# A change to a kernel

A Trainium2 kernel in raw Bass. Each change is traced through the code before it is run; then its result is given, and at the end why.

## The inputs

From the reference program:

~~~python
D_MODEL = 1024
BATCH = 1
SEQ = 256
DEPTH = 2
DEC_BATCH = 8
DEC_SEQ = 8
PAST_LEN = 1024
PAGE_SIZE = 128
N_MIXERS = 2
N_GDN_LAYERS = (DEPTH + 1) // 2
N_NSA_LAYERS = DEPTH // 2
RMS_EPS = 1e-6
GDN_QK_HEADS = 8
GDN_V_HEADS = 16
GDN_DK = 128
GDN_DV = 128
GDN_QK_DIM = GDN_QK_HEADS * GDN_DK
GDN_V_DIM = GDN_V_HEADS * GDN_DV
GDN_CONV_CH = 2 * GDN_QK_DIM + GDN_V_DIM
GDN_CONV_W = 4
GDN_CHUNK = 64
GDN_PROJ = GDN_CONV_CH + GDN_V_DIM + 2 * GDN_V_HEADS
NSA_HEADS = 16
NSA_KV_GROUPS = 4
NSA_GROUP_SIZE = NSA_HEADS // NSA_KV_GROUPS
NSA_DH = 64
NSA_Q_DIM = NSA_HEADS * NSA_DH
NSA_KV_DIM = NSA_KV_GROUPS * NSA_DH
NSA_N_KV = 6
NSA_N_GATES = 3
NSA_PROJ = NSA_Q_DIM + NSA_N_KV * NSA_KV_DIM + NSA_N_GATES * NSA_HEADS
CMP_STRIDE = 16
CMP_LEN = 2 * CMP_STRIDE
CMP_HIDDEN = 256
SEL_BLOCK = 64
SEL_TOPN = 8
WINDOW = 512
NSA_Q_BLOCK = 64
NEG_INF = -1e30
FORCE_SCORE = 1e9
D_FF = 2816
FFN_CONV_W = 3
kernel_name = "hybrid_gdn_nsa_convffn_step"
~~~

The reference program's inputs, by name, type and shape:

~~~text
x_prompt: float32 [1, 256, 1024]
x_sample: float32 [8, 8, 1024]
cache_nsa_kv: float32 [1, 80, 128, 4, 4, 64]
cache_nsa_win: float32 [1, 8, 512, 2, 4, 64]
state_gdn_s: float32 [1, 8, 16, 128, 128]
state_gdn_conv: float32 [1, 8, 3, 4096]
state_ffn_conv: float32 [2, 8, 2, 2816]
page_table: int32 [8, 8]
gdn_norm: float32 [1, 1024]
gdn_w_in: float32 [1, 1024, 6176]
gdn_conv_w: float32 [1, 4, 4096]
gdn_a_log: float32 [1, 16]
gdn_dt_bias: float32 [1, 16]
gdn_out_norm: float32 [1, 128]
gdn_w_out: float32 [1, 2048, 1024]
nsa_norm: float32 [1, 1024]
nsa_w_in: float32 [1, 1024, 2608]
nsa_cmp_pe: float32 [1, 2, 32, 64]
nsa_cmp_w1: float32 [1, 2, 32, 64, 256]
nsa_cmp_w2: float32 [1, 2, 256, 64]
nsa_w_out: float32 [1, 1024, 1024]
ffn_norm: float32 [2, 1024]
ffn_w_up: float32 [2, 1024, 5632]
ffn_conv_w: float32 [2, 3, 2816]
ffn_w_down: float32 [2, 2816, 1024]
final_norm: float32 [1024]
~~~

## The kernel

This version passes the check below. Parts that the changes do not touch are left out, as marked.

~~~python
from contextlib import ExitStack
import numpy as np
import concourse.bass as bass
from concourse import mybir
ALU = mybir.AluOpType
ACT = mybir.ActivationFunctionType
F32 = mybir.dt.float32
F32R = mybir.dt.float32r
I32 = mybir.dt.int32
AX = mybir.AxisListType
P = 128
D = 1024
# ... lines 13 to 15 left out
T = TP + TS
EPS = 1e-6
QKH, VH, DK = 8, 16, 128
# ... lines 19 to 23 left out
FF = 2816
# ... lines 25 to 61 left out
def constants():
    parts, where, at = [], {}, 0
# ... lines 64 to 75 left out
    pad = lambda a: np.concatenate([a, np.zeros((P - a.shape[0], a.shape[1]))])
# ... lines 77 to 84 left out
    low = [((t[:, None] >> k) % 2 == 1) & ((t[None, :] >> k) == (t[:, None] >> k) - 1) for k in range(7)]
# ... lines 86 to 135 left out
        self.sem, self.order, self.at, self.first = sem, order, 0, len(order) if lag else 1 if loop else 0
        self.index = {name: n for n, name in enumerate(order)}
        assert len(self.index) == len(order)
    def step(self, name):
        assert self.order[self.at] == name, (name, self.order[self.at])
        self.at = (self.at + 1) % len(self.order)
        return 1
    def count(self, name, it=0):
        return it * len(self.order) + self.index[name] + 1 + self.first
    def all_before(self, it, extra=0):
        return it * len(self.order) + extra + self.first
class Space:
    def __init__(self, low, high, cut, size):
        self.low, self.high, self.cut, self.size, self.at = low, high, cut, size, 0
    def take(self, *dims, parts=P, off=None):
        n = int(np.prod(dims))
        if off is None:
            off = self.at
            self.at += n
        assert off + n <= self.size and (off >= self.cut or off + n <= self.cut), (off, n)
        ap = self.high[0:parts, off - self.cut:off - self.cut + n] if off >= self.cut else self.low[0:parts, off:off + n]
        return shaped(ap, dims)
# ... lines 158 to 164 left out
def build(nc, ins, outs, where, base_cols):
    ctx = ExitStack()
    with ctx:
        def sem(name):
            return ctx.enter_context(nc.semaphore(name))
        def steps(name, order, loop=False, lag=False):
            return Steps(sem(name), order, loop, lag)
# ... lines 172 to 177 left out
        space = Space(sbuf_low, sbuf_high, cut, size)
        def rounded(name, ap):
            at = ap.offset + (cut if ap.tensor.name == sbuf_high.name else 0)
            dims = ap.shape[1:]
            n = int(np.prod(dims))
            twin = nc.alloc_sbuf_tensor_at(name, [P, n], F32R, offset=sbuf_at + 4 * at, align_bytes=4)
            return shaped(twin[:, 0:n], dims)
        tables = space.take(base_cols)
        def const(name, parts=P):
            at, n = where[name]
            return tables[0:parts, at:at + n]
        ident, ones = const("ident"), const("ones")
# ... lines 190 to 241 left out
        space.at = phase
# ... lines 243 to 248 left out
        for tb, rows in ((0, P), (1, P), (2, TS)):
# ... lines 250 to 274 left out
        def pe_start(pe):
# ... lines 276 to 287 left out
            pe.matmul(psum[:, SUM_BANK, 0:T], ones, rinv, start=True, stop=True).then_inc(pe_steps.sem, pe_steps.step("sum"))
# ... lines 289 to 299 left out
        def copy_turn(eng, n):
            pitch, dst, items, rows = turns[n]
# ... lines 302 to 328 left out
        def dve_start(dve):
# ... lines 330 to 336 left out
            def add_squares(c):
                sq = hT[:, :, CHUNKS[c]]
                dve.wait_ge(act_steps.sem, act_steps.count(f"square{c}"))
                dve.tensor_tensor(sq[:, 0:4], sq[:, 0:4], sq[:, 4:8], ALU.add).then_inc(dve_steps.sem, dve_steps.step(f"half{c}"))
                dve.wait_ge(dve_steps.sem, dve_steps.count(f"half{c}"))
                dve.tensor_tensor(sq[:, 0:2], sq[:, 0:2], sq[:, 2:4], ALU.add).then_inc(dve_steps.sem, dve_steps.step(f"quarter{c}"))
                dve.wait_ge(dve_steps.sem, dve_steps.count(f"quarter{c}"))
                dve.tensor_tensor(rinv[:, CHUNKS[c]], sq[:, 0, :], sq[:, 1, :], ALU.add).then_inc(dve_steps.sem, dve_steps.step(f"tile{c}"))
# ... lines 345 to 356 left out
            for k in range(KD + 1):
# ... lines 358 to 360 left out
                if k:
                    dve.wait_ge(x_hi, SPLITS["gdn_in"][0] + k)
                    dve.scalar_tensor_tensor(out=g_low_rounded(k - 1), in0=g_low(k - 1), scalar=1.0, in1=hT_rounded[:, k - 1, :],
                                             op0=ALU.mult, op1=ALU.subtract).then_inc(x_lo, 1)
            low_part(dve, "gdn_in", 1, KD * 2)
        class NormAhead:
# ... lines 367 to 381 left out
            def add(self, dve, k):
# ... lines 383 to 385 left out
                dve.tensor_tensor(rinv, rinv, conv_y[k % 2][:, 0:T], ALU.add).then_inc(self.dve_steps.sem, self.dve_steps.step(f"added{k}"))
# ... lines 387 to 390 left out
            def dve_tile(self, dve, k):
                dve.wait_ge(x_hi, SPLITS[self.units][0] + k + 1)
                dve.scalar_tensor_tensor(out=self.low_rounded(k), in0=xT[:, k, :], scalar=self.weight(k), in1=hT_rounded[:, k, :],
                                         op0=ALU.mult, op1=ALU.subtract).then_inc(x_lo, 1)
                if k:
                    self.add(dve, k)
            def pe_sum(self, pe):
                pe.wait_ge(self.dve_steps.sem, self.dve_steps.count(f"added{KD - 1}"))
                pe.matmul(psum[:, SUM_BANK, 0:T], ones, rinv, start=True, stop=True).then_inc(self.pe_steps.sem, self.pe_steps.step("sum"))
# ... lines 400 to 472 left out
        def low_part(eng, name, u, kn):
# ... lines 474 to 477 left out
            eng.tensor_tensor(ring_lo[w % RING][:, 0:kn * P], sl, hi[:, 0:kn * P], ALU.subtract).then_inc(lo_done, 1)
# ... lines 479 to 494 left out
        def multiply_unit(pe, name, i, j, tile, high, low, kn, lanes=(0, 1), from_tile=None):
# ... lines 496 to 536 left out
        def later_taps(dve, taps_done, tag, xp, y, taps, hist):
            n_out = TP + NB * (hist + TQ)
            for n in range(1, hist + 1):
                if n > 1:
                    dve.wait_ge(taps_done.sem, taps_done.count(f"{tag}t{n - 1}"))
                dve.scalar_tensor_tensor(out=y[:, 0:n_out], in0=xp[:, n:n + n_out], scalar=taps(n), in1=y[:, 0:n_out],
                                         op0=ALU.mult, op1=ALU.add).then_inc(taps_done.sem, taps_done.step(f"{tag}t{n}"))
# ... lines 544 to 548 left out
        space.at = phase
        qkv = space.take(NCT, T)
        z = space.take(VH, T)
        core = space.at
# ... lines 553 to 555 left out
        S3 = dict(tap=steps("gdn_first_tap", [f"tap{j}" for j in range(NTILE)]),
                  silu=steps("gdn_silu", [f"silu{j}" for j in range(NTILE)]),
                  conv=steps("gdn_conv", [x for j in range(NTILE) for x in conv_steps(f"{j}", GP)]))
# ... lines 559 to 562 left out
        def pe_gdn_in(pe):
# ... lines 564 to 566 left out
            with pe.Fori(0, NQ) as i:
                for j in range(4):
# ... lines 569 to 572 left out
                    for x in (2 * j, 2 * j + 1):
                        last = pe.transpose(psum[0:27, 4 + x // 4, (x % 4) * P:(x % 4 + 1) * P], tails[:, x, :], ident)
# ... lines 575 to 624 left out
        def pool_gdn_in(pool):
            pool.wait_ge(S1["act"].sem, S1["act"].count("g8"))
            pool.wait_ge(ab_split, 1)
            pool.tensor_tensor(w_ab_lo, w_ab, w_ab_hi, ALU.subtract).then_inc(ab_split, 1)
# ... lines 629 to 636 left out
        def dve_gdn_in(dve):
            for j in range(NCT):
                u, l = j // 2, j % 2
                dve.wait_ge(S3["tap"].sem, S3["tap"].count(f"tap{j}"))
                later_taps(dve, S3["conv"], f"{j}", xpg[l], conv_y[l], lambda n: gconv[:, j, NB * GP + n:NB * GP + n + 1], GP)
                if l == 0:
                    low_part(dve, "gdn_in", u + 2, KD * 2)
            for u in range(NCT // 2 + 2, 24):
# ... lines 645 to 660 stand in the diff
            act.wait_ge(ab_done, 1)
            act.wait_ge(small_in, 16 * 4)
            act.activation(gx[0], psum[0:VH, 7, 0:T], ACT.Exp, scale=-1.0).then_inc(act_steps.sem, act_steps.step("nbexp"))
            def squares(g):
                if g >= 2:
                    act.wait_ge(S4["pe"].sem, S4["pe"].count(f"sum{g - 2}"))
                act.activation(sq[g % 2], qkv[:, 4 * g:4 * g + 4, :], ACT.Square).then_inc(act_steps.sem, act_steps.step(f"sq{g}"))
# ... lines 668 to 674 left out
            act.activation(inv_qk, psum[0:VH, 4, 0:T], ACT.Sqrt, bias=eps_col[0:VH, :]).then_inc(act_steps.sem, act_steps.step("root"))
            act.wait_ge(act_steps.sem, act_steps.count("expn"))
            act.activation(gx[2], gx[2], ACT.Ln, bias=1.0).then_inc(act_steps.sem, act_steps.step("log"))
            act.activation(ea, a_log, ACT.Exp).then_inc(act_steps.sem, act_steps.step("ea"))
            act.wait_ge(dve_steps.sem, dve_steps.count("gap"))
            act.activation(rows4[:, C_E, :], gx[3], ACT.Exp).then_inc(act_steps.sem, act_steps.step("egap"))
            act.activation(gx[1], rows4[:, C_G, :], ACT.Exp).then_inc(act_steps.sem, act_steps.step("eg"))
# ... lines 682 to 694 stand in the diff
                dve.wait_ge(S4["pe"].sem, S4["pe"].count(f"wide{j}"))
                dve.scalar_tensor_tensor(out=qkv[:, j, :], in0=psum[:, j % 4, 0:T], scalar=float(DK) ** -0.5 if j < QKH else 1.0,
                                         in1=qkv[:, j, :], op0=ALU.mult, op1=ALU.mult).then_inc(dve_steps.sem, dve_steps.step(f"out{j}"))
            dve.wait_ge(act_steps.sem, act_steps.count("root"))
            dve.reciprocal(inv_qk, inv_qk).then_inc(dve_steps.sem, dve_steps.step("inv"))
            for j in range(8):
                normed(j)
            dve.wait_ge(act_steps.sem, act_steps.count("ea"))
            dve.tensor_tensor(gx[3], gx[3], gx[2], ALU.add).then_inc(dve_steps.sem, dve_steps.step("soft"))
            dve.wait_ge(dve_steps.sem, dve_steps.count("soft"))
            dve.tensor_scalar(gx[3], gx[3], ea, -1.0, ALU.mult, ALU.mult).then_inc(dve_steps.sem, dve_steps.step("g"))
            dve.wait_ge(dve_steps.sem, dve_steps.count("g"))
            dve.tensor_tensor_scan(rows4[:, C_G, :], const("carry", VH), gx[3], 0.0, ALU.mult, ALU.add).then_inc(dve_steps.sem, dve_steps.step("scan"))
            dve.wait_ge(dve_steps.sem, dve_steps.count("scan"))
            g = rows4[:, C_G, :]
            dve.tensor_tensor(gx[3][:, 0:TP].rearrange("p (a b) -> p a b", a=2),
                                     g[:, P - 1:TP:P].unsqueeze(2).to_broadcast([VH, 2, P]),
                                     g[:, 0:TP].rearrange("p (a b) -> p a b", a=2), ALU.subtract).then_inc(dve_steps.sem, dve_steps.step("gap0"))
            dve.tensor_tensor(seqs(gx[3][:, TP:T]), g[:, TP + TQ - 1:T:TQ].unsqueeze(2).to_broadcast([VH, NB, TQ]),
                                     seqs(g[:, TP:T]), ALU.subtract).then_inc(dve_steps.sem, dve_steps.step("gap"))
            for j in range(8, 12):
                normed(j)
# ... lines 717 to 722 stand in the diff
            turned = psum[:, 5, 0:3 * 4 * VH].rearrange("p (u c h) -> p u c h", u=3, c=4)
            dve.tensor_copy(gtok[:, 0:2], turned[:, 0:2]).then_inc(dve_steps.sem, dve_steps.step("tok"))
            dve.tensor_copy(gtok[TS:P, 2, C_N, :], turned[TS:P, 2, C_N, :])
            dve.tensor_copy(gtok[0:TS, 2], turned[0:TS, 2]).then_inc(dve_steps.sem, dve_steps.step("toks"))
        def pe_gates(pe):
            act_steps, dve_steps = S4["act"], S4["dve"]
# ... lines 729 to 734 left out
            def spread(j):
                if j >= 4:
                    pe.wait_ge(dve_steps.sem, dve_steps.count(f"out{j - 4}"))
                pe.matmul(psum[:, j % 4, 0:T], ident[0:VH, j:j + 1].to_broadcast([VH, P]), inv_qk, start=True, stop=True).then_inc(
                    S4["pe"].sem, S4["pe"].step(f"wide{j}"))
            pe.wait_ge(dve_steps.sem, dve_steps.count("inv"))
# ... lines 741 to 745 left out
            pe.wait_ge(dve_steps.sem, dve_steps.count("nb"))
            for u, (c0, n) in enumerate(((0, P), (P, P), (TP, TS))):
                for c in range(4):
                    at = (u * 4 + c) * VH
                    pe.transpose(psum[0:n, 5, at:at + VH], rows4[:, c, c0:c0 + n], ident[0:VH, 0:VH])
            at = (2 * 4 + C_N) * VH
            pe.matmul(psum[TS:P, 5, at:at + VH], gx[1][:, TP:T], ident[0:VH, 0:VH], start=True, stop=True).then_inc(S4["pe"].sem, S4["pe"].step("turned"))
        space.at = scratch
        W3 = 3 * P
        kS = space.take(W3)
        qS = space.take(T)
        hd = []
        for _ in range(2):
            start = space.at
# ... lines 760 to 766 stand in the diff
        kqmask = kmask_space[:, 0:NB * 2 * 32].rearrange("p (e b x c) -> p e b x c", e=2, b=4, x=2)
        for h in hd:
# ... lines 769 to 776 stand in the diff
        pair_of = lambda at, n: space.take(2, head_size, off=scratch + W3 + T)[:, :, at:at + n].rearrange("p h (c q j) -> p h c q j", q=4, j=32)
        at_blocks, bts_blocks = pair_of(T + W3, W3), pair_of(T + 2 * W3, W3)
        compact = [const("spare")[:, 192 * x:192 * (x + 1)] for x in range(4)]
        at_c, X_c, Y_c, P_c = (x.rearrange("p (h c j) -> p h c j", h=2, c=3) for x in compact)
        both = lambda names: [f"{x}{h}" for x in names for h in range(2)]
        S5 = dict(
            pe=steps("core_pe", ["gram0", "ktok", "gram"] + both(["rows"])
# ... lines 784 to 786 left out
            dve=steps("core_dve", both(["bts", "d", "cd", "at1"]) + ["atc", "ya", "yb", "x0"] + both(["at2"])
# ... lines 788 to 790 left out
            act=steps("core_act", both(["v"]) + ["ktok"] + both(["egc", "dec", "kdec", "r"]) + both(["qs"]) + both(["o"]) + ["k", "q"], lag=True),
            pool=steps("core_pool", ["lo0", "lo1", "kmask"] + [f"lo{m}" for m in range(2, 7)] + ["s0g0", "s0g1", "lo7", "spread0", "spread1"], lag=True))
        NC2 = 2 * NCMP
        UNITS_CMP = NB
        at = idle_at
        w1 = space.take(2, 16, CHID, off=at)
        w1_low, w1_high = (rounded(name, space.take(16, CHID, off=at + x * 16 * CHID)) for x, name in ((0, "w1_low"), (1, "w1_high")))
        at += 2 * 16 * CHID
        raw = [space.take(8, KV_DIM, off=at + x * 8 * KV_DIM) for x in range(2)]
        at += 16 * KV_DIM
        TURNED = 2
        turned = [space.take(4 * P, off=at + x * 4 * P) for x in range(TURNED)]
        turned_low = [rounded(f"turned_low{x}", turned[x]) for x in range(TURNED)]
        at += TURNED * 4 * P
        turned_high = [rounded(f"turned_high{x}", space.take(4 * P, off=o)) for x, o in ((0, at), (1, where["spare"][0] + 768))]
        at += 4 * P
        cmp_hid = [space.take(4 * NC2, off=xpg_at), space.take(4 * NC2, off=at)]
        at += 4 * NC2
        w2_cmp = space.take(4, DH, off=at)
        at += 4 * DH
        assert at <= cut
        ck_stage = space.take(2, NC2, off=gconv_at)
        cv_stage = space.take(2, KV_DIM, off=gconv_at + 2 * NC2, parts=NCMP)
# ... lines 814 to 821 left out
        C = dict(
            pe=steps("cmp_pe", ["t0", "t1", "u0"] + [x for m in range(2, 8) for x in (f"t{m}", f"u{m - 1}")] + ["h0", "u7", "o"], lag=True),
            act=steps("cmp_act", [f"{x}{m}" for m in range(8) for x in "cr"] + ["h0", "h1", "s"], loop=True))
        H_BANK, T_BANK = (5, 6), 7
        def sp_compress(sp):
# ... lines 827 to 830 left out
            def load_raw(g, v, x, taken=None):
                for n in range(2 * NPG):
                    page = sp.value_load(pages_sb[0:1, bass.ds(2 * NPG * g + NB * NPG * v + n, 1)], min_val=0, max_val=NPOOL - 1)
                    if n == 0 and taken is not None:
                        sp.wait_ge(C["pe"].sem, taken)
                    src = kv_sub[bass.ds(page, 1)].rearrange("o n s c -> (o n) s c")[:, 8 * x:8 * x + 8, v * KV_DIM:(v + 1) * KV_DIM]
                    sp.dma_start(raw[x][8 * n:8 * n + 8], src).then_inc(raw_in[x], 16)
            def store_pair(g, v):
                i = g + 4 * v
                for h in range(2):
                    sp.wait_ge(S5["dve"].sem, S5["dve"].count(f"snew{h}", i))
                    sp.dma_start(new[bass.ds(2 * i + h, 1)].rearrange("o k b v -> (o k) b v"), hd[h]["S0"]).then_inc(state_out, 16)
                    sp.dma_start(first[bass.ds(2 * i + h, 1)].rearrange("o k v -> (o k) v"), hd[h]["S"][:, 1, :]).then_inc(state_out, 16)
                sp.wait_ge(C["act"].sem, C["act"].count("s", i))
                if v == 0:
                    sp.dma_start(ck_dram[:, :, bass.ds(NC2 * g, NC2)], ck_stage).then_inc(cmp_out[0], 16)
                else:
                    sp.dma_start(cv_dram[:, bass.ds(2 * g, 2), :], cv_stage).then_inc(cmp_out[1], 16)
            def next_raw(g, v, x, i):
                load_raw(g, v, x, taken=C["pe"].count(f"t{4 * x + 3}", i))
            def load_w1_values(m):
                sp.wait_ge(C["pe"].sem, C["pe"].count(f"u{m}", 3))
                rows = ins["nsa_cmp_w1"][0, 1].rearrange("s d h -> (s d) h").rearrange("(a c p) h -> c p a h", p=P, a=2)
                sp.dma_start(w1[:, 0].rearrange("p (a c) h -> p c a h", a=2)[:, m], rows[m]).then_inc(w1_values_in[m], 16)
# ... lines 855 to 897 left out
        def hidden_part(pe, u, v, n):
# ... lines 899 to 902 left out
            for t, half, part in HIGH_FIRST[3 * piece:3 * piece + 3]:
# ... lines 904 to 906 left out
                rows = (turned_low if part == "low_rows" else turned_high)[m % TURNED][:, 8 * half:8 * half + 4 * NC2]
# ... lines 908 to 970 left out
        def pe_core_pair(pe, i, v):
# ... lines 972 to 991 left out
            for q, banks in ((0, A_BANK), (1, B_BANK)):
                for h in range(2):
# ... lines 994 to 996 left out
                    if q == 1:
                        last.then_inc(pe_steps.sem, pe_steps.step(f"rows{h}"))
# ... lines 999 to 1124 left out
        def take(act, i, x):
            if x == "k":
                return act.copy(kS[:, 0:T], one(qkv[:, bass.ds(QKH + i, 1), :]))
            return act.copy(qS, one(qkv[:, bass.ds(i, 1), :]))
        def act_core_pair(act, g, i, v):
# ... lines 1130 to 1132 left out
            for h in range(2):
                act.copy(hd[h]["v"][:, 0:T], one(qkv[:, bass.ds(2 * QKH + 2 * i + h, 1), :])).then_inc(act_steps.sem, act_steps.step(f"v{h}"))
# ... lines 1135 to 1137 left out
            for h in range(2):
                act.wait_ge(pe_steps.sem, pe_steps.count(f"rows{h}", i))
# ... lines 1140 to 1147 left out
            for h in range(2):
                for u in range(3):
                    last = act.activation(hd[h]["kdec"][:, u, :], ktok[:, u, :], ACT.Copy, scale=gtok[:, u, C_E, bass.ds(2 * i + h, 1)])
# ... lines 1151 to 1153 left out
            for h in range(2):
                act.wait_ge(pe_steps.sem, pe_steps.count(f"vtok{h}", i))
                for u in range(3):
                    r = P if u < 2 else TS
                    last = act.activation(hd[h]["R"][0:r, u, :], psum[0:r, A_BANK[h], u * P:(u + 1) * P], ACT.Copy,
                                          scale=gtok[0:r, u, C_B, bass.ds(2 * i + h, 1)])
                last.then_inc(act_steps.sem, act_steps.step(f"r{h}"))
            for h in range(2):
                act.wait_ge(pe_steps.sem, pe_steps.count(f"ks{h}", i))
                act.activation(hd[h]["vn"][TS:P, 2, :], psum[TS:P, B_BANK[h], 3 * P:4 * P], ACT.Copy,
                               scale=gtok[TS:P, 2, C_N, bass.ds(2 * i + h, 1)]).then_inc(act_steps.sem, act_steps.step(f"qs{h}"))
            copy_turned_rows(act, i, 6)
            copy_turned_rows(act, i, 7)
            for h in range(2):
                act.wait_ge(pe_steps.sem, pe_steps.count(f"o{h}", i))
                act.copy(one(o_heads[:, bass.ds(2 * i + h, 1), :]), psum[:, A_BANK[h], 0:T]).then_inc(act_steps.sem, act_steps.step(f"o{h}"))
            act.wait_ge(S5["pool"].sem, S5["pool"].count("kmask", i))
            for x in ("k", "q"):
                take(act, i + 1, x).then_inc(act_steps.sem, act_steps.step(x))
            hidden_silu(act, i, v, 0)
# ... lines 1174 to 1180 stand in the diff
            for h in range(2):
                rows_of(dve, 0, h).then_inc(dve_steps.sem, 2)
            dve.memset(kS[:, T:W3], 0.0).then_inc(pads, 1)
            for h in hd:
                for name in ("v", "at", "bts", "Y"):
                    dve.memset(h[name][:, T:W3], 0.0).then_inc(pads, 1)
            dve.wait_ge(pads, 9)
            for h in hd:
                dve.tensor_copy(h["qkd"][TS:P, TP:T], ident[TS:P, TS:P]).then_inc(pads, 1)
            col = lambda parts, u, c, i, h: gtok[0:parts, u, c, bass.ds(2 * i + h, 1)]
            with dve.Fori(0, QKH) as i:
                for h in range(2):
                    dve.wait_ge(pe_steps.sem, pe_steps.count(f"rows{h}", i))
                    dve.tensor_tensor(hd[h]["bts"][:, 0:T], psum[:, B_BANK[h], 0:T], const("strict3"), ALU.mult).then_inc(dve_steps.sem, dve_steps.step(f"bts{h}"))
                for h in range(2):
                    dve.wait_ge(act_steps.sem, act_steps.count(f"egc{h}", i))
                    for u, (c0, n) in enumerate(((0, P), (P, P), (TP, TS))):
                        last = dve.tensor_scalar(hd[h]["dec"][:, c0:c0 + n], psum[:, A_BANK[h], c0:c0 + n], col(P, u, C_G, i, h), 0.0,
                                                 ALU.subtract, ALU.min)
                    last.then_inc(dve_steps.sem, dve_steps.step(f"d{h}"))
                for h in range(2):
                    dve.wait_ge(act_steps.sem, act_steps.count(f"dec{h}", i))
                    dve.tensor_tensor(hd[h]["dec"], hd[h]["dec"], const("causal3"), ALU.mult).then_inc(dve_steps.sem, dve_steps.step(f"cd{h}"))
# ... lines 1204 to 1207 left out
                    dve.tensor_tensor(hd[h]["at"][:, 0:TP], psum[:, GQ_BANK, 0:TP], hd[h]["dec"][:, 0:TP], ALU.mult)
                    dve.tensor_tensor(hd[h]["at"][:, TP:T], psum[:, A_BANK[0], G_COLS], hd[h]["dec"][:, TP:T], ALU.mult).then_inc(dve_steps.sem, dve_steps.step(f"at1{h}"))
# ... lines 1210 to 1216 left out
                dve.tensor_tensor(six(compact[2]), six(compact[0]), const("block_level0T").unsqueeze(1).to_broadcast([P, 6, 32]),
                                  ALU.mult).then_inc(dve_steps.sem, dve_steps.step("ya"))
                dve.wait_ge(dve_steps.sem, dve_steps.count("ya", i))
                dve.tensor_tensor(Y_c, const("block_eye").rearrange("p (c j) -> p c j", c=3).unsqueeze(1).to_broadcast([P, 2, 3, 32]), Y_c,
                                  ALU.subtract).then_inc(dve_steps.sem, dve_steps.step("yb"))
# ... lines 1222 to 1224 left out
                    dve.tensor_tensor(hd[h]["at"][:, 0:T], hd[h]["at"][:, 0:T], hd[h]["bts"][:, 0:T], ALU.mult).then_inc(dve_steps.sem, dve_steps.step(f"at2{h}"))
                for k in range(1, SMALL):
# ... lines 1227 to 1229 left out
                    if k < 3:
                        dve.tensor_tensor(six(compact[3]), six(psum[:, B_BANK[0], 0:192]), const(f"block_level{k}").unsqueeze(1).to_broadcast([P, 6, 32]),
                                          ALU.mult).then_inc(dve_steps.sem, dve_steps.step(f"cp{k}"))
                    else:
                        for h in range(2):
                            last = dve.tensor_tensor(P_c[:, h, 0:2, :], out_of(B_BANK[0])[:, h], const(f"block_level{k}").unsqueeze(1).to_broadcast([P, 2, 32]), ALU.mult)
# ... lines 1236 to 1241 left out
                    dve.tensor_tensor(X_c[:, :, 0:nc_, :], X_c[:, :, 0:nc_, :], out_of(B_BANK[1]), ALU.subtract).then_inc(dve_steps.sem, dve_steps.step(f"cx{k}"))
# ... lines 1243 to 1247 left out
                own = const("own_block").rearrange("p (q j) -> p q j", q=4)
# ... lines 1249 to 1253 left out
                for k in range(SMALL, LEVELS):
                    n = TP
                    for h in range(2):
                        dve.wait_ge(pe_steps.sem, pe_steps.count(f"p{k}{h}", i))
                        pair = lambda ap: ap.rearrange("p (a b) -> p a b", a=2)
                        dve.tensor_tensor(pair(hd[h]["P"][:, 0:n]), pair(psum[:, A_BANK[h], 0:n]),
                                          const(f"level{k}").unsqueeze(1).to_broadcast([P, 2, P]), ALU.mult).then_inc(dve_steps.sem, dve_steps.step(f"p{k}{h}"))
                    for x, nm, banks in (("x", "X", A_BANK), ("y", "Y", B_BANK)):
                        if x == "x" and k == LEVELS - 1:
                            continue
                        for h in range(2):
                            dve.wait_ge(pe_steps.sem, pe_steps.count(f"{x}{k}{h}", i))
                            dve.tensor_tensor(hd[h][nm][:, 0:n], hd[h][nm][:, 0:n], psum[:, banks[h], 0:n], ALU.subtract).then_inc(dve_steps.sem, dve_steps.step(f"{x}{k}{h}"))
                for h in range(2):
                    dve.wait_ge(pe_steps.sem, pe_steps.count(f"ks{h}", i))
                    dve.wait_ge(act_steps.sem, act_steps.count(f"r{h}", i))
                    dve.scalar_tensor_tensor(out=hd[h]["R"][0:TS, 2, :], in0=psum[0:TS, B_BANK[h], 3 * P:4 * P], scalar=col(TS, 2, C_N, i, h),
                                                    in1=hd[h]["R"][0:TS, 2, :], op0=ALU.mult, op1=ALU.add).then_inc(dve_steps.sem, dve_steps.step(f"rs{h}"))
# ... lines 1272 to 1279 left out
                for h in range(2):
                    dve.wait_ge(pe_steps.sem, pe_steps.count(f"ks1{h}", i))
                    dve.scalar_tensor_tensor(out=hd[h]["R"][:, 1, :], in0=psum[:, B_BANK[h], P:2 * P], scalar=col(P, 1, C_N, i, h),
                                                    in1=hd[h]["R"][:, 1, :], op0=ALU.mult, op1=ALU.add).then_inc(dve_steps.sem, dve_steps.step(f"r1{h}"))
# ... lines 1284 to 1286 left out
                for h in range(2):
# ... lines 1288 to 1290 left out
                    dve.scalar_tensor_tensor(out=hd[h]["S"][:, 1, :], in0=hd[h]["S"][:, 0, :], scalar=hd[h]["egc"][:, TP - 1:TP],
                                                    in1=psum[:, B_BANK[h], 3 * P:4 * P], op0=ALU.mult, op1=ALU.add).then_inc(dve_steps.sem, dve_steps.step(f"s2{h}"))
# ... lines 1293 to 1295 left out
                for h in range(2):
# ... lines 1297 to 1299 left out
                    dve.tensor_tensor(x, x, psum[:, A_BANK[h]:A_BANK[h] + 2, :], ALU.add).then_inc(dve_steps.sem, dve_steps.step(f"snew{h}"))
# ... lines 1301 to 1310 left out
        def split_w1(pool, v, m):
# ... lines 1312 to 1316 left out
            pool.tensor_tensor(part(w1_low), part(w1[:, 0]), part(w1_high), ALU.subtract).then_inc(w1_split, 1)
        def pool_core_pair(pool, g, i, v, split=False):
            def low_rows(m):
# ... lines 1320 to 1322 left out
                pool.tensor_tensor(turned_low[m % TURNED], turned[m % TURNED], turned_high[m % TURNED], ALU.subtract).then_inc(
# ... lines 1324 to 1335 left out
            for h in range(2):
                pool.dma_start(hd[h]["S0"], st[bass.ds(2 * i + h, 1)].rearrange("o k b v -> (o k) b v")).then_inc(state_in, 16)
# ... lines 1338 to 1344 left out
            for h in range(2):
                pool.wait_ge(dve_steps.sem, dve_steps.count(f"vns{h}", i))
                pool.tensor_tensor(hd[h]["spread"][0:TS], hd[h]["vn"][0:TS, 2, :].unsqueeze(1).to_broadcast([TS, 4, P]),
                                   const("tok_four", TS).unsqueeze(2).to_broadcast([TS, 4, P]), ALU.mult).then_inc(pool_steps.sem, pool_steps.step(f"spread{h}"))
        space.at = scratch
# ... lines 1350 to 1372 left out
        def pe_gate_norm(pe):
# ... lines 1374 to 1379 left out
            pe.wait_ge(S6["dve"].sem, S6["dve"].count("inv"))
            for j in range(VH):
                if j >= 4:
                    pe.wait_ge(S6["dve"].sem, S6["dve"].count(f"out{j - 4}"))
                pe.matmul(psum[:, SPREAD_BANKS[j % 4], 0:T], ident[0:VH, j:j + 1].to_broadcast([VH, P]), inv16, start=True, stop=True).then_inc(
                    S6["pe"].sem, S6["pe"].step(f"wide{j}"))
        def dve_gate_norm(dve):
# ... lines 1387 to 1394 left out
            dve.reciprocal(inv16, inv16).then_inc(dve_steps.sem, dve_steps.step("inv"))
            for j in range(VH + 1):
# ... lines 1397 to 1401 left out
                if j:
                    dve.wait_ge(x_hi, SPLITS["gdn_out"][0] + j)
                    dve.tensor_tensor(o_lo[:, j - 1, :], z[:, j - 1, :], o_hi[:, j - 1, :], ALU.subtract).then_inc(x_lo, 1)
# ... lines 1405 to 1407 left out
        def pe_add(pe, name, high, low, kn, from_tile=None):
# ... lines 1409 to 1413 left out
        def add_tile(dve, name, j):
            dve.wait_ge(unit_done, product_count(name, 0, j, 1))
            dve.tensor_tensor(xT[:, j, :], xT[:, j, :], bank(name, j, 1)[:, 0:T], ALU.add).then_inc(lane_free[1], 1)
        def ffn_stage(l, norm, next_norm):
# ... lines 1418 to 1426 left out
            rows = space.take(FF, parts=18, off=dead)
# ... lines 1428 to 1475 left out
            def act(eng):
# ... lines 1477 to 1485 left out
                def copy_rows(g, n):
                    eng.wait_ge(tails_turned, g + 1)
                    eng.copy(rows[:, 512 * g:512 * g + n * P], psum[0:nt, 4, 0:n * P]).then_inc(rows_copied, 1)
# ... lines 1489 to 1513 left out
            def dve(eng):
# ... lines 1515 to 1528 left out
                def hidden_low(u):
                    eng.wait_ge(x_hi, SPLITS[down][0] + u + 1)
                    eng.scalar_tensor_tensor(out=hidden_lo[:, u, :], in0=hid[:, u, :], scalar=1.0, in1=hidden_hi[:, u, :], op0=ALU.mult, op1=ALU.subtract).then_inc(x_lo, 1)
# ... lines 1532 to 1555 left out
            def pool(eng):
# ... lines 1557 to 1563 left out
                eng.dma_start(outs["ffn_conv_prompt"][l].rearrange("b w c -> (b w) c"), rows[0:FP, :]).then_inc(stored, 16)
                eng.dma_start(outs["ffn_conv_sample"][l].rearrange("b w c -> (b w) c"), rows[FP:nt, :]).then_inc(stored, 16)
# ... lines 1566 to 1568 left out
        def nsa_stages():
# ... lines 1570 to 1653 left out
            def pool_in(pool):
# ... lines 1655 to 1660 left out
                pool.tensor_tensor(w_gate_lo, w_gate, w_gate_hi, ALU.subtract).then_inc(gate_split, 1)
# ... lines 1662 to 1753 left out
            def act_rows(act):
# ... lines 1755 to 1761 left out
                def copy_hidden_rows(kv, name):
                    act.wait_ge(R["dve"].sem, R["dve"].count("zero"))
# ... lines 1764 to 1772 left out
                for n, (tb, rows, q) in enumerate(groups):
                    if n % 2:
                        act.wait_ge(pe_steps.sem, pe_steps.count(f"g{n}"))
                        act.copy(rows_dst(tb, rows, q), psum[0:rows, n % 4, :]).then_inc(act_steps.sem, act_steps.step(f"g{n}"))
# ... lines 1777 to 1779 left out
            def dve_rows(dve):
                dve_steps, pe_steps, act_steps = R["dve"], R["pe"], R["act"]
                dve.memset(z_rows[64:P], 0.0).then_inc(dve_steps.sem, dve_steps.step("zero"))
                sub_copies(dve, "dve")
                dve.wait_ge(act_steps.sem, act_steps.count("gexp"))
                dve.tensor_scalar(gates48, gates48, 1.0, None, ALU.add).then_inc(dve_steps.sem, dve_steps.step("den"))
                dve.wait_ge(dve_steps.sem, dve_steps.count("den"))
                dve.reciprocal(gates48, gates48).then_inc(dve_steps.sem, dve_steps.step("gate"))
                for n, (tb, rows, q) in enumerate(groups):
                    if n % 2 == 0:
                        dve.wait_ge(pe_steps.sem, pe_steps.count(f"g{n}"))
                        dve.tensor_copy(rows_dst(tb, rows, q), psum[0:rows, n % 4, :]).then_inc(dve_steps.sem, dve_steps.step(f"g{n}"))
# ... lines 1792 to 1799 left out
                dve.tensor_tensor(gate_wide, gate_p[0:TS, 2, :].unsqueeze(1).to_broadcast([TS, NB, 48]),
                                         const("tok_seq", TS).unsqueeze(2).to_broadcast([TS, NB, 48]), ALU.mult).then_inc(dve_steps.sem, dve_steps.step("gwide"))
# ... lines 1802 to 1805 left out
                dve.tensor_reduce(gate_s, gate_pick.rearrange("p b (h c) -> p b c h", c=3), AX.X, ALU.add).then_inc(dve_steps.sem, dve_steps.step("gsum"))
# ... lines 1807 to 1880 left out
            def stream_mixed(sp):
# ... lines 1882 to 1896 left out
                with sp.Fori(0, NB) as it:
# ... lines 1898 to 1907 left out
                    sp.dma_start(v_win, win_rows[bass.ds(it, 1)].rearrange("o p t c -> (o p) t c")[:, :, KV_DIM:]).then_inc(v_in, 16)
# ... lines 1909 to 1946 left out
            def pe_turn_compressed(pe, it):
                pe.wait_ge(A["dve"].sem, A["dve"].count("pcmp", it))
                pe.transpose(psum[:, Z_BANK, 0:P], sc_wide, ident).then_inc(A["pe"].sem, A["pe"].step("pc"))
# ... lines 1950 to 1975 left out
            def pe_mixed_part(pe, i, gp, last=False):
# ... lines 1977 to 2032 left out
                pe.transpose(psum[0:TS, Z_BANK, P:2 * P], sw[:, WIN:], ident).then_inc(ps.sem, ps.step("ptn"))
# ... lines 2034 to 2082 left out
                pe.transpose(psum[:, Z_BANK, 0:P], o_wide, ident).then_inc(ps.sem, ps.step("ot"))
# ... lines 2084 to 2087 left out
            def act_take_values(act, it):
                act.copy(cv_now, one(cv[:, bass.ds(it, 1), :])).then_inc(A["act"].sem, A["act"].step("cv"))
# ... lines 2090 to 2157 left out
            def dve_compressed_max(dve, it):
                a = A["dve"]
                dve.wait_ge(A["pe"].sem, A["pe"].count("cmp", it))
                dve.tensor_tensor(sc, psum[:, Y_BANK, 0:NCMP], table("bias_cmp"), ALU.add).then_inc(a.sem, a.step("scmp"))
# ... lines 2162 to 2172 left out
            def dve_rank(dve, it):
# ... lines 2174 to 2182 left out
                dve.tensor_tensor(cmpg, cmpg, cmpe, ALU.add).then_inc(a.sem, a.step("gte"))
                dve.wait_ge(a.sem, a.count("gte", it))
                dve.tensor_reduce(rank, cmpg, AX.X, ALU.add).then_inc(a.sem, a.step("rank"))
# ... lines 2186 to 2203 left out
            def dve_mixed_part(dve, i, gp, last=False):
# ... lines 2205 to 2210 left out
                for h in range(2):
                    dve.scalar_tensor_tensor(out=s0[:, h], in0=table("dist0").unsqueeze(1).to_broadcast([P, 2, P]), scalar=slopes[h],
                                             in1=psum[:, P_BANK[h], 0:256].rearrange("p (a b) -> p a b", a=2), op0=ALU.mult, op1=ALU.add).then_inc(ds.sem, ds.step(f"s0{h}"))
                for h in range(2):
                    dve.scalar_tensor_tensor(out=sc_p[:, h].rearrange("p (a b) -> p a b", a=2), in0=table("cdist", 2), scalar=slopes[h],
                                             in1=psum[:, P_BANK[h], 256:288].rearrange("p (a b) -> p a b", a=2)[:, :, 0:PCMP], op0=ALU.mult, op1=ALU.add).then_inc(ds.sem, ds.step(f"sc{h}"))
# ... lines 2217 to 2222 left out
                dve.tensor_tensor(sw[:, 0:WIN], psum[:, X_BANK[2], :], table("bias_win"), ALU.add).then_inc(ds.sem, ds.step("swin"))
                dve.tensor_tensor(sw[:, WIN:], psum[:, Y_BANK, 128:128 + TS], new, ALU.add).then_inc(ds.sem, ds.step("swn"))
# ... lines 2225 to 2227 left out
                dve.tensor_tensor(ss[:, 0:PAST].rearrange("p (a b) -> p a b", a=2), psum[:, X_BANK[0]:X_BANK[1] + 1, :], table("bias_sel", 2), ALU.add).then_inc(ds.sem, ds.step("ssel"))
                dve.tensor_tensor(ss[:, PAST:], psum[:, Y_BANK, 64:64 + TS], new, ALU.add).then_inc(ds.sem, ds.step("ssn"))
# ... lines 2230 to 2232 left out
                dve.tensor_tensor(blocks, blocks, pen.unsqueeze(2).to_broadcast([P, n14, SELB]), ALU.add).then_inc(ds.sem, ds.step("spen"))
# ... lines 2234 to 2251 left out
                dve.tensor_reduce(o_tok[:, 0, :, bass.ds(DH * i, DH)], o_parts[:, :, 0:3, :].rearrange("p h b d -> p h d b"), AX.X, ALU.add).then_inc(ds.sem, ds.step("reda"))
                dve.wait_ge(ps.sem, ps.count("sb", i))
                for h in range(2):
                    dve.scalar_tensor_tensor(out=s1[:, h], in0=table("dist1").unsqueeze(1).to_broadcast([P, 2, TP]), scalar=slopes[h],
                                             in1=psum[:, P_BANK[h], :].rearrange("p (a b) -> p a b", a=2), op0=ALU.mult, op1=ALU.add).then_inc(ds.sem, ds.step(f"s1{h}"))
# ... lines 2257 to 2259 left out
                dve.reciprocal(sm[:, 1:3], sm[:, 1:3]).then_inc(ds.sem, ds.step("inv"))
                dve.wait_ge(ds.sem, ds.count("inv", i))
# ... lines 2262 to 2275 left out
                parts = mixed_parts.rearrange("p (b d) -> p b d", b=3)
                dve.tensor_tensor(parts, psum[:, X_BANK[2], 0:3 * DH].rearrange("p (b d) -> p b d", b=3), cc.unsqueeze(2).to_broadcast([P, 3, DH]), ALU.mult).then_inc(ds.sem, ds.step("mul"))
                dve.wait_ge(ds.sem, ds.count("mul", i))
                dve.tensor_reduce(o_s, parts.rearrange("p b d -> p d b"), AX.X, ALU.add).then_inc(ds.sem, ds.step("red"))
# ... lines 2280 to 2286 left out
                dve.tensor_reduce(o_tok[:, 1, :, bass.ds(DH * i, DH)], o_parts[:, :, 3:6, :].rearrange("p h b d -> p h d b"), AX.X, ALU.add).then_inc(ds.sem, ds.step("redb"))
# ... lines 2288 to 2291 left out
                for e in range(2):
                    dve.tensor_copy(hT[64 * e:64 * e + DH, :, bass.ds(TP + TQ * i, TQ)], ot[:, :, e, :]).then_inc(ds.sem, ds.step(f"oT{e}"))
# ... lines 2294 to 2325 left out
            def dve_out(dve):
# ... lines 2327 to 2329 left out
                for k in range(KD):
                    dve.wait_ge(x_hi, SPLITS["nsa_out"][0] + k + 1)
                    dve.tensor_tensor(out_lo[:, k, :], hT[:, k, :], out_hi[:, k, :], ALU.subtract).then_inc(x_lo, 1)
                for n in range(1, 4):
                    low_part(dve, "nsa_out", n, KD * 2)
                for n in range(4):
                    for l in range(2):
                        dve.wait_ge(tile_done[l], product_count("nsa_out", 0, n, l))
                        x = xT[:, 2 * n + l, :]
                        dve.tensor_tensor(x, x, bank("nsa_out", n, l)[:, 0:T], ALU.add).then_inc(lane_free[l], 1)
# ... lines 2340 to 2458 left out
        def _(pe):
            project, rows, mixed, prompt_turn, project_out = nsa["pe"]
# ... lines 2461 to 2491 left out
        def _(act):
            project, rows, mixed, prompt_turn, project_out = nsa["act"]
# ... lines 2494 to 2523 left out
        def _(dve):
            project, rows, mixed, prompt_turn, project_out = nsa["dve"]
# ... lines 2526 to 2555 left out
        def _(pool):
            project, rows, mixed = nsa["pool"]
# ... lines 2558 to 2612 left out
~~~

## The check

Each version is built for the chip and then run in the instruction-level simulator with its race detector on. The run must end, and the outputs must be finite and agree with the reference within bounds. A version can fail by a data race, a semaphore race, a deadlock, NaN or inf, wrong values, a read of memory that it has not written, or a refusal by the build. The simulator fills memory that was never written with NaN and refuses most reads of bytes that still belong to an earlier tile.

## Change 1, to the kernel above

~~~diff
--- before.py
+++ after.py
@@ -645,16 +645,20 @@
                 low_part(dve, "gdn_in", u, KD * 2)
         space.at = core
         rows4 = space.take(4, T, parts=VH)
+        LOW_AT = 32
+        rows_split = space.take(2, T, parts=LOW_AT + VH, off=core)
+        head_pick = const("spare")[0:LOW_AT + VH, 1280:1280 + VH + 2]
         gtok = space.take(3, 4, VH)
         scratch = space.at
         gx = [space.take(T, parts=VH) for _ in range(4)]
+        rows_high = rounded("gate_rows_high", space.take(2, T, off=scratch + 2 * T))[0:VH]
         ea = space.take(1, parts=VH)
         sq = [space.take(4, T) for _ in range(2)]
         inv_qk = space.take(T, parts=VH)
         C_G, C_B, C_E, C_N = range(4)
         S4 = dict(pe=steps("gates_pe", [f"sum{g}" for g in range(4)] + [f"wide{j}" for j in range(VH)] + ["turned"]),
-                  dve=steps("gates_dve", ["pad", "dt", "relu", "den", "beta", "inv"] + [f"out{j}" for j in range(8)] + ["soft", "g", "scan", "gap0", "gap"]
-                            + [f"out{j}" for j in range(8, 12)] + ["nb"] + [f"out{j}" for j in range(12, VH)] + ["tok", "toks"]),
+                  dve=steps("gates_dve", ["pad", "zero", "dt", "relu", "den", "beta", "inv"] + [f"out{j}" for j in range(8)] + ["soft", "g", "scan", "gap0", "gap"]
+                            + [f"out{j}" for j in range(8, 12)] + ["nb", "high", "low"] + [f"out{j}" for j in range(12, VH)] + ["tok", "toks"]),
                   act=steps("gates_act", ["nbexp", "sq0", "sq1", "sq2", "sq3", "abs", "expn", "root", "log", "ea", "egap", "eg"]))
         def act_gates(act):
             act_steps, dve_steps = S4["act"], S4["dve"]
@@ -682,13 +686,16 @@
         def dve_gates(dve):
             dve_steps, act_steps = S4["dve"], S4["act"]
             dve.memset(gtok, 0.0).then_inc(dve_steps.sem, dve_steps.step("pad"))
+            dve.memset(rows_split[0:LOW_AT], 0.0).then_inc(dve_steps.sem, dve_steps.step("zero"))
             dve.wait_ge(ab_done, 1)
+            dve.tensor_tensor(head_pick, ident[0:LOW_AT + VH, 0:VH + 2], ident[0:LOW_AT + VH, LOW_AT:LOW_AT + VH + 2], ALU.add)
             dve.wait_ge(small_in, 16 * 4)
             dve.tensor_scalar(gx[1], psum[0:VH, 6, 0:T], dt_bias, None, ALU.add).then_inc(dve_steps.sem, dve_steps.step("dt"))
             dve.wait_ge(dve_steps.sem, dve_steps.count("dt"))
             dve.tensor_scalar(gx[3], gx[1], 0.0, None, ALU.max).then_inc(dve_steps.sem, dve_steps.step("relu"))
             dve.wait_ge(act_steps.sem, act_steps.count("nbexp"))
             dve.tensor_scalar(gx[0], gx[0], 1.0, None, ALU.add).then_inc(dve_steps.sem, dve_steps.step("den"))
+            dve.wait_ge(dve_steps.sem, dve_steps.count("zero"))
             dve.wait_ge(dve_steps.sem, dve_steps.count("den"))
             dve.reciprocal(rows4[:, C_B, :], gx[0]).then_inc(dve_steps.sem, dve_steps.step("beta"))
             def normed(j):
@@ -717,6 +724,9 @@
             dve.wait_ge(act_steps.sem, act_steps.count("eg"))
             dve.scalar_tensor_tensor(out=rows4[:, C_N, :], in0=rows4[:, C_B, :], scalar=-1.0, in1=gx[1],
                                             op0=ALU.mult, op1=ALU.mult).then_inc(dve_steps.sem, dve_steps.step("nb"))
+            dve.tensor_scalar(rows_high, rows4[:, 0:2, :], 1.0, None, ALU.mult).then_inc(dve_steps.sem, dve_steps.step("high"))
+            dve.wait_ge(dve_steps.sem, dve_steps.count("high"))
+            dve.tensor_tensor(rows_split[LOW_AT:LOW_AT + VH], rows4[:, 0:2, :], rows_high, ALU.subtract).then_inc(dve_steps.sem, dve_steps.step("low"))
             for j in range(12, VH):
                 normed(j)
             dve.wait_ge(S4["pe"].sem, S4["pe"].count("turned"))
@@ -760,7 +770,7 @@
             h = dict(X=space.take(T), v=space.take(W3), at=space.take(W3), bts=space.take(W3), egc=space.take(T),
                      qkd=space.take(T), qd=space.take(T), kdec=space.take(3, P), S=space.take(2, P), S0=space.take(NB, P))
             h["spread"] = space.take(NB // 2, P, off=start)
-            h["rows"] = space.take(2, T, parts=32 + VH, off=space.at)
+            h["rows"] = rounded(f"head_rows{len(hd)}", space.take(2, T, off=space.at))
             h["R"], h["vn"] = space.take(3, P), space.take(3, P)
             hd.append(h)
         ktok = space.take(3, P)
@@ -769,8 +779,9 @@
             h["P"] = h["bts"]
             h["Y"] = space.take(W3)
             h["dec"] = h["Y"][:, 0:T]
-        row_src = [hd[h]["rows"][32 * h:32 * h + VH] for h in range(2)]
-        row_ones = [ones[32 * h:32 * h + VH, :] for h in range(2)]
+        ones_rounded = rounded("ones_rounded", ones)
+        row_src = [hd[h]["rows"][64 * h:64 * h + LOW_AT + VH] for h in range(2)]
+        row_ones = [ones_rounded[64 * h:64 * h + LOW_AT + VH, :] for h in range(2)]
         o_heads = qkv[:, 2 * QKH:, :]
         SMALL, LEVELS = 5, 7
         head_size = 320 + 3 * W3 + 3 * T + W3 + 2 * P + NB * P + 6 * P
@@ -1174,7 +1185,7 @@
             hidden_silu(act, i, v, 1)
             stage_compressed(act, g, i, v)
         def rows_of(dve, i, h):
-            return dve.tensor_scalar(row_src[h], rows4[:, 0:2, :], ident[0:VH, bass.ds(2 * i + h, 1)], None, ALU.mult)
+            return dve.tensor_scalar(row_src[h], rows_split, head_pick[:, bass.ds(2 * i + h, 1)], None, ALU.mult)
         def dve_core(dve):
             dve_steps, pe_steps, act_steps, pool_steps = S5["dve"], S5["pe"], S5["act"], S5["pool"]
             dve.sem_inc(dve_steps.sem, dve_steps.first - 4)
~~~

### Trace

1. Hunks in order.
   - a: adds `rows_split` (48 partitions × 2T) over `rows4`'s first two rows, `head_pick` in `spare` columns 1280:1298, `rows_high` (F32R) over gx[2] and gx[3], and steps "zero", "high" and "low".
   - b: adds the memset of `rows_split[0:32]`, the `head_pick` add without an increment, and a wait on "zero".
   - c: adds the "high" and "low" instructions after "nb".
   - d: `h["rows"]` becomes an F32R twin on 128 partitions at the offset of R and vn.
   - e: adds `ones_rounded`. `row_src` is now partitions 0:48 and 64:112, and `row_ones` matches.
   - f: `rows_of` reads `rows_split` and `head_pick`.

2. Arithmetic of the split. "high" writes F32R copies of rows 0 and 1 of `rows4`. "low" writes their residue to partitions 32:48. `rows_of` multiplies by a column of `head_pick`. `ident[0:48, 0:18]` gives a one at (r, r) for r < 18, and `ident[0:48, 32:50]` gives a one at (32+c, c). For i=0, h=0, column 0 picks partitions 0 and 32. At i=3, h=1, column 7 picks 7 and 39. At i=7, h=1, column 15 picks 15 and 47. A lookahead to i=8 uses columns 16 and 17. Partitions 16 and 17 of `rows_split` are zero and partitions 48 and 49 are absent, so the result is finite and zero. Summing both rows with ones rebuilds high plus low. The values are right.

3. Is every byte of `rows_split` written? Partitions 0:32 come from "zero", then 0:16 are overwritten by "beta" (row C_B) and "scan" (row C_G), and 32:48 by "low". "beta" stands after `wait_ge(... count("zero"))`, which orders the overwrite. No NaN partition is left among the 48.

4. Semaphore counts. The order list has "pad", "zero", "dt" and later "nb", "high", "low", "out12", and the calls issue in that sequence. "zero" is count 2 and "dt" is 3. Other engines ask by name, so `count` follows the shift. The step assertions hold.

5. Does `rows_high` trample live gx data? It covers scratch+640 to scratch+1280, gx[2] and gx[3]. gx[2] is last read by "soft", awaited before "g". gx[3] is last read by ACT's "egap", which precedes "eg", and DVE waits for "eg" before "nb". PE's last gx read is gx[1]. This overlay closes. "high" reads rows written by "beta" and "scan", both below awaited counts, and "low" waits for "high".

6. `head_pick` has no increment. The Trainium skill's TensorE and PSUM pages describe the VectorE queue as strict FIFO, and its VectorE page says a DRAIN is not a visibility fence. Here DVE later waits on "dt", "den", "soft" and "scan", all updates of instructions issued after it, so an in-order completion covers it. `spare` columns up to 1280 are taken by `compact` (0 to 768) and `turned_high[1]` (768 to 1280). The width of `spare` and any other user of columns 1280:1298 are in left-out lines. No failure is derived there.

7. The "zero" memset is issued before `wait_ge(ab_done, 1)` and touches core to core+2T. `gtok`'s memset was already there at core+4T. What the projection stage kept at `core` is left out, so the printed lines leave this open.

8. Row tiles. `row_src[0]` is 48 partitions from 0 and `row_src[1]` is 48 from 64, both legal starts for 48 partitions. `rows` spans 2T = 640 columns; R holds 384 and vn[0:2] the next 256, so vn[:, 2] stays clear. The enlarged partitions reach R[64:112, 2], which ACT does not write (r = TS); the printed R read of u=2, DVE's "rs", stays on 0:TS, and PE's is not printed. `pads` never initialises R, so no kept constant is seen to be lost. The first `rows` write sits at scratch+4800 for head 0, beyond the gates' buffers, which end at scratch+4161.

9. `ones_rounded` names bytes that were loaded as the fp32 constant `ones`. A one is exact in the rounded format. The bytes are written, though nothing writes them under the F32R name, and how the build treats that is not printed. It remains a secondary risk.

10. Who orders "low" before the first `rows_of` read? Before the change, `rows_of(dve, 0, h)` read `rows4[:, 0:2]`, written by "beta" and "scan", and DVE waits on "scan" itself. After it, the read includes partitions 32:48, written by "low". After "low", DVE issues `normed(12)` to `normed(15)`, each waiting on PE's "wide{j}". It then waits on "turned", issues the three `gtok` copies, and in `dve_core` runs `sem_inc` and both `rows_of`. None of these waits names DVE's "low" or a later DVE count.

11. Could a PE wait carry it? `spread(j)` waits for `out{j-4}`: wide12 needs out8, wide15 needs out11. The counts out8 to out11 stand before "nb", hence before "low". "turned" follows PE's `count("nb")`, one step before "high" and two before "low". So every printed path back to DVE ends at "nb". The first wait there that demands more is `wait_ge(pads, 9)`, after both `rows_of`.

12. Does distance close it? Between "low" and the read stand four scalar_tensor_tensor and three tensor_copy instructions. The Trainium skill's VectorE page says a same-engine read-after-write is not made safe by the DRAIN, and that an intervening DVE op removed the stale read on silicon. The values are therefore probably right. A detector that asks for a semaphore edge still sees an unordered pair, and the neighbouring code waits on its own semaphore for such reads ("dt", "den", "soft", "g", "scan", "high"). The block that calls `dve_gates` and `dve_core` is left out, so a wait there could close it.

13. A related place: `qS` covers scratch+384 to scratch+704, so ACT's first "q" copy overlaps `rows_high` columns 640 to 704, which "low" reads. ACT's prologue wait is left out. If it follows only "turned", the same gap appears between engines.

14. Weighing: the split's values, counts, overlays and partitions close. The gap left in the printed lines is the write of `rows_split[32:48]` by "low" against the first two `rows_of` reads, with no wait reaching "low". It would be met on every schedule by a detector that does not credit queue order. The forecast is a data race, tempered by the unseen caller and by the seven instructions between.

Verdict before the run: it fails with a data race (chance of passing: 44 in 100).

### Result

The version read memory that it had not written, or went out of bounds.

~~~text
RuntimeError: Attempt to read data for sbuf tensor ones_rounded_67 (id: 27) accessed memory that's potentially conflicting with
  - sbuf_resident (line 173, 
~~~

## Trying a fix

Step 9 found this: the read of `ones_rounded_67` meets bytes written as `sbuf_resident` (line 173; the message is cut there). The twin needs its own write. Columns `core + 2 * T` onward are dead after "turned" and spare the fp32 `ones`. Step 10's missing wait on "low" is added too.

~~~diff
--- before.py
+++ after.py
@@ -732,4 +732,6 @@
             dve.wait_ge(S4["pe"].sem, S4["pe"].count("turned"))
             turned = psum[:, 5, 0:3 * 4 * VH].rearrange("p (u c h) -> p u c h", u=3, c=4)
+            dve.wait_ge(dve_steps.sem, dve_steps.count("low"))
+            dve.tensor_scalar(ones_rounded, ones, 1.0, None, ALU.mult)
             dve.tensor_copy(gtok[:, 0:2], turned[:, 0:2]).then_inc(dve_steps.sem, dve_steps.step("tok"))
             dve.tensor_copy(gtok[TS:P, 2, C_N, :], turned[TS:P, 2, C_N, :])
@@ -780,5 +782,5 @@
             h["Y"] = space.take(W3)
             h["dec"] = h["Y"][:, 0:T]
-        ones_rounded = rounded("ones_rounded", ones)
+        ones_rounded = rounded("ones_rounded", space.take(P, off=core + 2 * T))
         row_src = [hd[h]["rows"][64 * h:64 * h + LOW_AT + VH] for h in range(2)]
         row_ones = [ones_rounded[64 * h:64 * h + LOW_AT + VH, :] for h in range(2)]
~~~

The twin is now written under its own name after "turned", when PE has read `rows4` rows C_E and C_N, and before "toks" and the `rows_of` increments. No count or space total changes, since the 128 columns lie inside `rows4`. A left-out user of those columns on higher partitions, a left-out late read of C_E, or another fault in the core stage remains possible. Passing is more likely than not. Chance of passing: 68 in 100.

The patched version passed the check.

The run confirms that a twin with its own place and writer passes; it was not run on a chip. The `low` wait is not needed: the caller, in left-out lines, has `dve.drain()` between `dve_gates` and `dve_core`. "Columns `core + 2 * T` onward are dead" is too wide: `gtok` starts at `core + 4 * T` and is live. The 128 columns lie inside row C_E alone. That C_E, and the same columns on partitions 16 to 127, are unused after "turned" rests partly on left-out lines. The change keeps all it set out to do.

## Why change 1 failed

The rule comes from the check text: the simulator refuses most reads of bytes that still belong to an earlier tile. `rounded` calls `nc.alloc_sbuf_tensor_at`, which makes a second tensor over the same bytes, and no printed line wrote the constants under that second name. Before the change `row_ones` sliced `ones` itself, so name and writer agreed. The other twins of the change are filled under their own names: `rows_high` by "high" and each head's `h["rows"]` by `rows_of`. The first reader of the twin is likely PE's row matmul, in left-out lines.

On a chip the old version should be harmless here: both names give one address, the table is already in use by `matmul(..., ones, rinv, ...)` and 1.0 is exact when rounded. That follows from the code and is not run. The repair satisfies ownership and changes no value.

The trace in hindsight. Step 9 reached the place and kept it only as "a secondary risk". It wrote that "nothing writes them under the F32R name" and then called the treatment "not printed". The check text prints it, and the failing read does not depend on the schedule. It should have ranked first. Step 14 was also false in saying that the overlays close: `ones_rounded` over `ones` was the overlay that did not, and step 14 left it out of the weighing.

Steps 10 to 12 and 14 preferred "low" against `rows_of`. The failing run reported no race, but it ended at the twin, and the patched version adds a wait on "low". Even so, that wait was not needed: the left-out caller has `dve.drain()` between `dve_gates` and `dve_core`, after "low" and before both `rows_of`. Step 14's "on every schedule" rested on a detector that gives the seven instructions between no credit, which step 12 assumed.

Step 13's overlap of `qS` with `rows_high`, columns 640 to 704 from `scratch`, stands in the patched version and was not reported. The sizes in step 8 recount correctly: 4800 and 4161.

To carry over. When a change lays a second named tensor over existing SBUF bytes, find for each such twin the instruction that writes it under that name before its first read. For most reads, correct bytes written under the old name do not satisfy this simulator.
